# A change to a kernel

A Trainium2 kernel in Tile. Each change is traced through the code before it is run; then its result is given, and at the end why.

## The inputs

From the reference program:

~~~python
D_MODEL = 1024
BATCH = 1
SEQ = 512
DEPTH = 2
GRID_W = 64
CTX_LEN = 256
HEAD_DIM = 64
H_ATT = 6
H_KV = 2
H_RET = 4
H_SSD = 6
SSD_GROUPS = 2
SSD_STATE = 128
SSD_CONV = 5
D_ATT = H_ATT * HEAD_DIM
D_KV = H_KV * HEAD_DIM
D_RET = H_RET * HEAD_DIM
D_SSD = H_SSD * HEAD_DIM
D_XBC = D_SSD + 2 * SSD_GROUPS * SSD_STATE
D_MIX = D_ATT + D_RET + D_SSD
D_FF = 4 * D_MODEL
IN_SPLITS = (D_ATT, D_KV, D_KV, D_RET, D_RET, D_RET, D_RET, D_SSD, D_XBC, 2 * H_SSD)
D_IN = sum(IN_SPLITS)
Q_BLOCK = 128
CHUNK = 128
ROPE_THETA = 10000.0
EPS = 1e-6
F32 = jnp.float32
kernel_name = 'hybrid_parallel_heads_dit_block'
_first_inputs = setup_inputs
_narrow_inputs = setup_inputs
~~~

The reference program's inputs, by name, type and shape:

~~~text
x: float32 [1, 512, 1024]
c: float32 [1, 1024]
ctx: float32 [1, 256, 1024]
c_ctx: float32 [1024]
w_mod: float32 [2, 1024, 6144]
b_mod: float32 [2, 6144]
norm_g: float32 [2, 4, 1024]
w_in: float32 [2, 1024, 2956]
w_out: float32 [2, 1024, 1024]
q_norm_g: float32 [2, 64]
k_norm_g: float32 [2, 64]
ret_decay_logit: float32 [2, 2, 4]
ret_gn_g: float32 [2, 256]
ret_gn_b: float32 [2, 256]
ssd_conv_w: float32 [2, 5, 896]
ssd_conv_b: float32 [2, 896]
ssd_dt_bias: float32 [2, 2, 6]
ssd_a_log: float32 [2, 2, 6]
ssd_d: float32 [2, 6]
ssd_norm_g: float32 [2, 384]
w_ff1: float32 [2, 1024, 4096]
w_ff2: float32 [2, 4096, 1024]
~~~

## The kernel

This version passes the check below. Parts that the changes do not touch are left out, as marked.

~~~python
from contextlib import ExitStack
import numpy as np
import concourse.bass as bass
import concourse.tile as tile
from concourse import mybir
from concourse._compat import with_exitstack
F32 = mybir.dt.float32
F32R = mybir.dt.float32r
F16 = mybir.dt.float16
I32 = mybir.dt.int32
BF16 = mybir.dt.bfloat16
AF = mybir.ActivationFunctionType
ALU = mybir.AluOpType
AX = mybir.AxisListType
PSUM = bass.MemoryType.PSUM
DRAM = bass.MemoryType.DRAM
D = 1024
SEQ = 512
CTX = 256
TOK = SEQ + CTX
DEPTH = 2
KC = D // 128
FF = 4 * D
GRID_W = 64
THETA = 10000.0
EPS = 1e-6
C_ID, C_TU, C_TL, C_COS, C_SIN, C_END = 0, 128, 256, 384, 640, 896
STRIP = 1152
QA, KA, VA, QR, KR, VR, GR, Z0, XBC, DT0 = 0, 384, 512, 640, 896, 1152, 1408, 1664, 2048, 2944
R_B, R_G, R_CW, R_CB, R_SG, R_END = 0, 48, 80, 115, 122, 125
P_QG, P_KG, P_DTB, P_AL, P_RD, P_SD, P_END = 0, 64, 128, 140, 152, 160, 166
# ... lines 32 to 50 left out
def bc(ap, axis, n):
    a = ap.unsqueeze(axis)
    shape = list(a.shape)
    shape[axis] = n
    return a.broadcast_to(shape)
# ... lines 56 to 85 left out
):
    nc = tc.nc
    V, S, G, T = nc.vector, nc.scalar, nc.gpsimd, nc.tensor
    def dump(name, ap):
        if dbg is not None and name in dbg:
            nc.sync.dma_start(dbg[name], ap)
    cp = ctx.enter_context(tc.tile_pool(name="cp", bufs=1))
    sm = ctx.enter_context(tc.tile_pool(name="sm", bufs=2))
    wp = ctx.enter_context(tc.tile_pool(name="wp", bufs=1))
    pp = ctx.enter_context(tc.tile_pool(name="pp", bufs=2, space=PSUM))
    dp = ctx.enter_context(tc.tile_pool(name="dp", bufs=1, space=DRAM))
    def pA(shape, name):
        return pp.tile(shape, F32, tag="pa", name=name)
    def pB(shape, name):
        return pp.tile(shape, F32, tag="pb", name=name)
    def pC(shape, name):
        return pp.tile(shape, F32, tag="pc", name=name)
    cst = cp.tile([128, C_END], F32, name="cst")
    nc.sync.dma_start(cst, cst_d)
    ident = cst[:, C_ID : C_ID + 128]
    triu = cst[:, C_TU : C_TU + 128]
    tril = cst[:, C_TL : C_TL + 128]
    cosv = cst[:, C_COS : C_COS + 256].rearrange("p (t d) -> p t d", t=4)
    sinv = cst[:, C_SIN : C_SIN + 256].rearrange("p (t d) -> p t d", t=4)
    strip = cp.tile([128, STRIP], F16, name="strip")
    nc.sync.dma_start(strip, strip_d)
    ones = cp.tile([128, 1], F32, name="ones")
    G.memset(ones, 1.0)
    zero = cp.tile([1, 2], BF16, name="zero")
    G.memset(zero, 0.0)
    onehot = cp.tile([128, 12], F32R, name="onehot")
    V.tensor_tensor(onehot, cst[:, C_ID : C_ID + 12], cst[:, C_ID + 32 : C_ID + 44], ALU.add)
    def transpose(o, i):
        T.transpose(o, i, ident[: i.shape[0], : i.shape[0]])
    def rsqrt(y, xin, n):
        h = sm.tile([128, n], F32, tag="rq_h", name="rq_h")
        t = sm.tile([128, n], F32, tag="rq_t", name="rq_t")
        i = sm.tile([128, n], I32, tag="rq_i", name="rq_i")
        V.tensor_single_scalar(i, xin.bitcast(I32), 1, ALU.arith_shift_right)
        V.tensor_scalar(y.bitcast(I32), i, -1.0, float(0x5F3759DF), ALU.mult, ALU.add)
        V.tensor_scalar(h, xin, -0.5, None, ALU.mult)
        for _ in range(3):
            if n == 1:
                V.scalar_tensor_tensor(t, y, h, y, ALU.mult, ALU.mult)
            else:
                V.tensor_tensor(t, y, y, ALU.mult)
                V.tensor_tensor(t, t, h, ALU.mult)
            V.scalar_tensor_tensor(y, t, 1.5, y, ALU.add, ALU.mult)
    def softplus(y, xin, n):
        e = sm.tile([128, n], F32, tag="sp_e", name="sp_e", bufs=1)
        s = sm.tile([128, n], F32, tag="sp_s", name="sp_s", bufs=1)
        q = sm.tile([128, n], F32, tag="sp_q", name="sp_q", bufs=1)
        V.scalar_tensor_tensor(e, xin, -1.0, xin, ALU.mult, ALU.min)
        S.activation(e, e, AF.Exp)
        V.tensor_scalar(s, e, 2.0, None, ALU.add)
        V.reciprocal(s, s)
        V.tensor_tensor(s, s, e, ALU.mult)
        V.tensor_tensor(q, s, s, ALU.mult)
        V.tensor_scalar(e, q, 2.0 / 17, 2.0 / 15, ALU.mult, ALU.add)
        for k in (13, 11, 9, 7, 5, 3, 1):
            V.tensor_tensor(e, e, q, ALU.mult)
            V.tensor_scalar(e, e, 2.0 / k, None, ALU.add)
        V.tensor_tensor(e, e, s, ALU.mult)
        V.scalar_tensor_tensor(y, xin, 0.0, e, ALU.max, ALU.add)
    def wraw(src, shape, name):
        r = wp.tile([128, 1024], F32, tag="wr", name=f"wr_{name}", bufs=3)
        v = r[:, : shape[1] * shape[2]].rearrange("p (a b) -> p a b", a=shape[1])
        for s_ap, c0, n0 in src:
            nc.sync.dma_start(v[:, :, c0 : c0 + n0], s_ap)
        return v
    def wunit(src, shape, name, lo_eng=None, pool=None):
        h = (pool or wp).tile([128, 2048], F32R, tag="wh", name=f"wh_{name}", bufs=1 if pool else 3)
        l = (pool or wp).tile([128, 2048], F32R, tag="wl", name=f"wl_{name}", bufs=1 if pool else 3)
        A, n = shape[1], shape[2]
        hv = h[:, : A * n].rearrange("p (a b) -> p a b", a=A)
        lv = l[:, : A * n].rearrange("p (a b) -> p a b", a=A)
        step = A if A * n <= 1024 else A // 2
        for a0 in range(0, A, step):
            r = wraw(src(a0, step), (128, step, n), f"{name}_{a0}")
            S.activation(hv[:, a0 : a0 + step], r, AF.Copy)
            (lo_eng or V).tensor_tensor(lv[:, a0 : a0 + step], r, hv[:, a0 : a0 + step].bitcast(F32), ALU.subtract)
        return hv, lv
    def wcols(w, k0, cols):
        return lambda a0, an: [(krows(w, k0 + a0, an, c, n), o, n) for c, o, n in cols]
    def krows(w, k0, kn, c0, cn):
        return w[k0 * 128 : (k0 + kn) * 128, c0 : c0 + cn].rearrange("(k p) n -> p k n", p=128)
    crow = sm.tile([16, 128], F32, tag="crow", name="crow", bufs=1)
    nc.sync.dma_start(crow[0:8], c[0].rearrange("(k p) -> k p", p=128))
    nc.sync.dma_start(crow[8:16], c_ctx.rearrange("(k p) -> k p", p=128))
    cps = pC([128, 16], "cps")
    transpose(cps, crow)
    craw = sm.tile([128, 16], F32, tag="craw", name="craw")
    cth = sm.tile([128, 16], F32, tag="cth", name="cth")
    S.activation(craw, cps, AF.Copy, scale=0.5)
    S.activation(cth, craw, AF.Tanh)
    csil = cp.tile([128, KC, 2], F32, name="csil")
    V.scalar_tensor_tensor(csil.rearrange("p k v -> p v k"), cth.rearrange("p (v k) -> p v k", v=2), 1.0,
                           craw.rearrange("p (v k) -> p v k", v=2), ALU.add, ALU.mult)
    chl = cp.tile([128, KC, 4], F32R, name="chl")
    V.tensor_copy(chl[:, :, 0:4:2], csil)
    V.tensor_tensor(chl[:, :, 1:4:2], csil, chl[:, :, 0:4:2].bitcast(F32), ALU.subtract)
    grow = [dp.tile([2, 2, D], F32, name=f"grow{l}") for l in range(DEPTH)]
    pcol = [cp.tile([128, R_END], F32, name=f"pcol{l}") for l in range(DEPTH)]
    abc = [cp.tile([128, 4, KC, 2], F32, name=f"abc{l}") for l in range(DEPTH)]
    def load_pcol(l):
        r = sm.tile([R_END, 128], F32, tag="prow", name=f"prow{l}", bufs=1)
        v = lambda ap: ap.rearrange("(k p) -> k p", p=128)
        for r0, n, ap in (
            (R_B, 48, b_mod[l]),
            (R_G, 32, norm_g[l].rearrange("a b -> (a b)")),
            (R_CB, 7, conv_b[l]),
            (R_SG, 3, ssd_norm_g[l]),
        ):
            nc.sync.dma_start(r[r0 : r0 + n], v(ap))
        nc.sync.dma_start(r[R_CW : R_CW + 35], conv_w[l].rearrange("s (k p) -> (s k) p", p=128))
        q = pC([128, R_END], f"pps{l}")
        transpose(q, r)
        S.activation(pcol[l], q, AF.Copy)
        V.tensor_scalar(pcol[l][:, R_CW : R_CB + 7], pcol[l][:, R_CW : R_CB + 7], 0.5, None, ALU.mult)
    def mod_cols(l, sec, q, nrow):
        which = sec // 2
        k0 = 4 * (sec % 2)
        o = pC([128, 4, nrow], f"mps{l}_{sec}")
        for k in range(4):
            transpose(o[:, k, :], q[:, k * 128 : (k + 1) * 128])
        t = sm.tile([128, 2, 4], F32, tag="mc_t", name=f"mc{l}_{sec}")
        tk = t.rearrange("p s k -> p k s")
        boff = R_B + 4 * sec
        bcol = bc(pcol[l][:, boff : boff + 4], 2, 2)
        if nrow == 2:
            V.tensor_tensor(tk, o, bcol, ALU.add)
        else:
            u = sm.tile([128, 4, 4], F32, tag="mc_u", name=f"mu{l}_{sec}")
            S.activation(u, o, AF.Copy)
            V.tensor_tensor(tk, u[:, :, 0:4:2], u[:, :, 1:4:2], ALU.add)
            V.tensor_tensor(tk, tk, bcol, ALU.add)
        g0 = R_G + {0: 0, 1: 0, 2: 8, 3: 0, 4: 16, 5: 24}[which] + k0
        gcol = pcol[l][:, g0 : g0 + 4]
        if which in (0, 3):
            V.tensor_copy(abc[l][:, 1 if which == 0 else 3, k0 : k0 + 4, :], tk)
        elif which in (1, 4):
            V.scalar_tensor_tensor(abc[l][:, 0 if which == 1 else 2, k0 : k0 + 4, :], tk, 1.0, bc(gcol, 2, 2),
                                   ALU.add, ALU.mult)
        else:
            V.tensor_tensor(t, t, bc(gcol, 1, 2), ALU.mult)
            o = pC([8, 128], f"gps{l}_{sec}")
            transpose(o, t.rearrange("p s k -> p (s k)"))
            r = sm.tile([8, 128], F32, tag="grow", name=f"grow{l}_{sec}")
            S.activation(r, o, AF.Copy)
            for st in range(2):
                dst = grow[l][which // 3, st, k0 * 128 : (k0 + 4) * 128]
                nc.sync.dma_start(dst.rearrange("(k p) -> k p", p=128), r[4 * st : 4 * st + 4])
    def mod_exact(l, sec, raw):
        q = pB([2, 512], f"mq{l}_{sec}")
        for k in range(KC):
            v = raw(f"m{l}_{sec}_{k}")
            nc.sync.dma_start(v, w_mod[l, k * 128 : (k + 1) * 128, sec * 512 : (sec + 1) * 512])
            T.matmul(q, csil[:, k, :], v, start=k == 0, stop=k == KC - 1)
            yield
        r = sm.tile([4, 512], F32, tag="mrow", name=f"mr{l}_{sec}", bufs=1)
        S.activation(r[0:2], q, AF.Copy)
        mod_cols(l, sec, r[0:2], 2)
    def mod_split(l, sec, pool=None):
        q = pB([4, 512], f"mq{l}_{sec}")
        for u in range(4):
            if pool is None:
                if u % 2 == 0:
                    hu, lu = wunit(wcols(w_mod[l], 2 * u, [(sec * 512, 0, 512)]), (128, 4, 512), f"m{l}_{sec}_{u}", G)
                h, lo = hu[:, 2 * (u % 2) : 2 * (u % 2) + 2], lu[:, 2 * (u % 2) : 2 * (u % 2) + 2]
            else:
                h = pool.tile([128, 2, 512], F32R, tag="mh", name=f"mh{l}_{sec}_{u}")
                lo = pool.tile([128, 2, 512], F32R, tag="ml", name=f"ml{l}_{sec}_{u}")
                r = wraw(wcols(w_mod[l], 0, [(sec * 512, 0, 512)])(2 * u, 2), (128, 2, 512), f"m{l}_{sec}_{u}")
                S.activation(h, r, AF.Copy)
                V.tensor_tensor(lo, r, h.bitcast(F32), ALU.subtract)
            for k in range(2):
                for w in (h, lo):
                    T.matmul(q, chl[:, 2 * u + k, :], w[:, k, :], start=(u == 0 and k == 0 and w is h),
                             stop=(u == 3 and k == 1 and w is lo))
            if u < 3:
                yield
        r = sm.tile([4, 512], F32, tag="mrow", name=f"mr{l}_{sec}", bufs=1)
        S.activation(r, q, AF.Copy)
        mod_cols(l, sec, r, 4)
        yield
    def gate_row(pool, l, which, stream):
        g = pool.tile([128, D], F32, tag="gate", name=f"gr{l}{which}{stream}")
        nc.sync.dma_start(g, grow[l][which, stream].partition_broadcast(128))
        return g
    def norm_stat(src, junk):
        ss = sm.tile([128, 1], F32, tag="nss", name="nss")
        rs = sm.tile([128, 1], F32, tag="nrs", name="nrs")
        S.activation(junk, src, AF.Square, accum_out=ss)
        V.tensor_scalar(ss, ss, 1.0 / D, EPS, ALU.mult, ALU.add)
        rsqrt(rs, ss, 1)
        return rs
    def modulate(q, xv, tt, l, which, hT, lo_eng=None):
        st = 0 if tt < 4 else 1
        for k in range(KC):
            A = abc[l][:, 2 * which, k, st : st + 1]
            B = abc[l][:, 2 * which + 1, k, st : st + 1]
            if k >= KC // 2:
                S.activation(xv[:, k, :], q[:, k, :], AF.Identity, bias=B, scale=A)
            else:
                V.tensor_scalar(xv[:, k, :], q[:, k, :], A, B, ALU.mult, ALU.add)
        hi, lo = hT
        S.activation(hi[:, tt], xv, AF.Copy)
        (lo_eng or V).tensor_tensor(lo[:, tt], xv, hi[:, tt].bitcast(F32), ALU.subtract)
    def norm_tile(src, xh, tt, l, which, hT, lo_eng=None):
        rs = norm_stat(src, xh)
        S.activation(xh, src, AF.Copy, scale=rs)
        q = pA([128, KC, 128], "nps")
        for k in range(KC):
            transpose(q[:, k, :], xh[:, k * 128 : (k + 1) * 128])
        modulate(q, xh.rearrange("p (k t) -> p k t", k=KC), tt, l, which, hT, lo_eng)
    def mm3(o, a, b, first, last):
        T.matmul(o, a[0], b[0], start=first, stop=False)
        T.matmul(o, a[0], b[1], start=False, stop=False)
        T.matmul(o, a[1], b[0], start=False, stop=last)
    xmid = [dp.tile([TOK, D], F32, name=f"xmid{l}") for l in range(DEPTH)]
    xend = dp.tile([TOK, D], F32, name="xend")
    def rows(ap, tt):
        return ap[tt * 128 : (tt + 1) * 128, :]
    def x_in(l, tt):
        if l == 0:
            return rows(x[0], tt) if tt < 4 else rows(xctx[0], tt - 4)
        return rows(xend, tt)
    def tiles(pool, name, n=6):
        return (pool.tile([128, n, KC, 128], F32R, tag="bigh", name=f"{name}_h"),
                pool.tile([128, n, KC, 128], F32R, tag="bigl", name=f"{name}_l"))
    def big(pool, name, ntok=TOK):
        return (pool.tile([128, KC, ntok], F32R, tag="bigh", name=f"{name}_h"),
                pool.tile([128, KC, ntok], F32R, tag="bigl", name=f"{name}_l"))
    def mixers(l, mp, hT, alloc_mix):
        wc = l < DEPTH - 1
        NQ = 6 if wc else 4
        NT = NQ * 128
        t3 = lambda shape, name, dt=F32: mp.tile(shape, dt, tag="t3", name=f"{name}{l}", bufs=4)
        u3 = lambda shape, name, dt=F32: mp.tile(shape, dt, tag="u3", name=f"{name}{l}", bufs=6)
        n9 = lambda shape, name, dt=F32: mp.tile(shape, dt, tag="n9", name=f"{name}{l}", bufs=2)
        m6 = lambda shape, name, dt=F32: mp.tile(shape, dt, tag="m6", name=f"{name}{l}", bufs=3)
        s1 = lambda shape, name, dt=F32: mp.tile(shape, dt, tag="s1", name=f"{name}{l}", bufs=3)
        par = pars[l]
        qad = dp.tile([TOK, 384], F32, name=f"qad{l}")
        kad = dp.tile([TOK, 128], F32, name=f"kad{l}")
        vad = dp.tile([TOK, 128], F32, name=f"vad{l}")
        qrd = dp.tile([TOK, 256], F32, name=f"qrd{l}")
        krd = dp.tile([TOK, 256], F32, name=f"krd{l}")
        vrd = dp.tile([TOK, 256], F32, name=f"vrd{l}")
        sgd = dp.tile([TOK, 256], F32, name=f"sgd{l}")
        szd = dp.tile([TOK, 384], F32, name=f"szd{l}")
        ssdd = dp.tile([TOK, 384], F32, name=f"ssdd{l}")
        attd = dp.tile([384, TOK], F32, name=f"attd{l}")
        tv = lambda d, n=6: d[0 : n * 128].rearrange("(t p) c -> p t c", p=128)
        v3 = lambda ap: ap.rearrange("p (h d) -> p h d", d=64)
        v4 = lambda ap: ap.rearrange("p (h x d) -> p h x d", x=2, d=32)
        hh, hl = hT
        def tm_group(name, n, cols, nt, consume, banks=(pB,)):
            us = [wunit(wcols(w_in[l], 4 * u, cols), (128, 4, n), f"{name}{l}{u}") for u in range(2)]
            for tt in range(nt):
                q = banks[tt % len(banks)]([128, 512], f"{name}p{l}{tt}")
                for k in range(KC):
                    mm3(q[:, :n], (hh[:, tt, k, :], hl[:, tt, k, :]),
                        (us[k // 4][0][:, k % 4, :], us[k // 4][1][:, k % 4, :]), k == 0, k == KC - 1)
                consume(tt, q)
                yield
        def run(gen, n=99):
            for _ in range(n):
                if next(gen, 0) == 0:
                    break
        def stage(n, name):
            return mp.tile([128, 512], F32, tag="st", name=f"st_{name}{l}", bufs=3)[:, :n]
        def rope(st, t, nh):
            t2 = s1([128, 384], "rp")[:, : nh * 64]
            sv = sinv[:, t].rearrange("p (x d) -> p x d", x=2)
            G.tensor_tensor(v4(t2)[:, :, :, 0:16], v4(st)[:, :, :, 16:32], bc(sv[:, :, 0:16], 1, nh), ALU.mult)
            G.tensor_tensor(v4(t2)[:, :, :, 16:32], v4(st)[:, :, :, 0:16], bc(sv[:, :, 16:32], 1, nh), ALU.mult)
            G.tensor_tensor(v3(st), v3(st), bc(cosv[:, t], 1, nh), ALU.mult)
            G.tensor_tensor(st, st, t2, ALU.add)
        def qk_norm(q, st, t, nh, goff, ms=None):
            n = nh * 64
            late = ms is not None
            if not late:
                ms = sm.tile([128, 8], F32, tag="qk_m", name="qk_m")[:, :nh]
                rs = sm.tile([128, 8], F32, tag="qk_r", name="qk_r")[:, :nh]
            sq = s1([128, 384], "sq")[:, :n]
            S.activation(sq, q, AF.Square)
            S.activation(st, q, AF.Copy)
            V.tensor_reduce(ms, v3(sq), AX.X, ALU.add)
            G.tensor_tensor(v3(st), v3(st), bc(par[:, goff : goff + 64], 1, nh), ALU.mult)
            if t < 4:
                rope(st, t, nh)
            if not late:
                V.tensor_scalar(ms, ms, 1.0 / 64, EPS, ALU.mult, ALU.add)
                rsqrt(rs, ms, nh)
                G.tensor_tensor(v3(st), v3(st), bc(rs, 2, 64), ALU.mult)
        dtr = mp.tile([128, 6, 12], F32, tag="dtr", name=f"dtr{l}")
        def c_kv(t, q):
            st = stage(256, f"kv{t}")
            V.tensor_tensor(dtr[:, t, :], q[:, 256:268], par[:, P_DTB : P_DTB + 12], ALU.add)
            S.activation(st[:, 128:256], q[:, 128:256], AF.Copy)
            qk_norm(q[:, 0:128], st[:, 0:128], t, 2, P_KG)
            nc.sync.dma_start(tv(kad)[:, t, :], st[:, 0:128])
            nc.sync.dma_start(tv(vad)[:, t, :], st[:, 128:256])
        run(tm_group("kv", 268, [(KA, 0, 256), (DT0, 256, 12)], 6, c_kv, (pB, pC)))
        def mod_secs(*secs):
            if l == 0:
                for s in secs:
                    yield from mod_split(0, s)
        def chain(*gens):
            for g in gens:
                yield from g
        mods_gen = mod_secs(*range(4, 10))
        dtv = mp.tile([128, 6, 12], F32, tag="dtv", name=f"dtv{l}")
        la = mp.tile([128, 6, 12], F32, tag="la", name=f"la{l}")
        fcol = mp.tile([128, 6, 64], F32, tag="fcol", name=f"fcol{l}")
        wst = mp.tile([128, 6, 12], F32, tag="wst", name=f"wst{l}")
        dec = mp.tile([128, 6, 12], F32, tag="dec", name=f"dec{l}")
        expf = mp.tile([128, 6, 12], F32, tag="expf", name=f"expf{l}")
        ncol = mp.tile([128, 6, 12], F32, tag="ncol", name=f"ncol{l}")
        frow = u3([128, TOK], "frow", F32R)
        def decays():
            softplus(dtv.rearrange("p a b -> p (a b)"), dtr.rearrange("p a b -> p (a b)"), 72)
            ea = sm.tile([128, 12], F32, tag="ea", name=f"ea{l}")
            S.activation(ea, par[:, P_AL : P_AL + 12], AF.Exp)
            V.scalar_tensor_tensor(la, dtv, -1.0, bc(ea, 1, 6), ALU.mult, ALU.mult)
            lav = la.rearrange("p a b -> p (a b)")
            G.memset(fcol, 0.0)
            q = pC([128, 3, 72], f"cum{l}")
            T.matmul(q[:, 0], triu, lav, start=True, stop=True)
            T.matmul(q[:, 1], tril, lav, start=True, stop=True)
            T.matmul(q[:, 2], ones.broadcast_to([128, 128]), lav, start=True, stop=True)
            qc6 = q.rearrange("p x (a b) -> p x a b", a=6)
            for o in (0, 32):
                S.activation(fcol[:, :, o : o + 6], qc6[:, 0, :, 0:6], AF.Copy)
                S.activation(fcol[:, :, o + 6 : o + 12], qc6[:, 1, :, 6:12], AF.Copy)
            S.activation(dec, qc6[:, 2], AF.Exp)
            S.activation(expf, fcol[:, :, 0:12], AF.Exp)
            V.tensor_tensor(wst, qc6[:, 2], fcol[:, :, 0:12], ALU.subtract)
            S.activation(wst, wst, AF.Exp)
            V.tensor_tensor(wst, wst, dtv, ALU.mult)
            V.tensor_scalar(ncol, fcol[:, :, 0:12], -1.0, None, ALU.mult)
            G.memset(frow[64:128].bitcast(F32), 0.0)
            q = pA([64, TOK], f"frp{l}")
            for t in range(6):
# ... lines 431 to 433 left out
        BT, CT = {}, {}
# ... lines 435 to 438 left out
        def conv_chunk(j):
            on = wc or j < 5
            h, lo = cwu[j]
            cin = t3([128, 776], "cin")
# ... lines 443 to 487 left out
        def ssd_mask(g):
            q = pA([128, 6, 128], f"G{l}{g}")
            for t in range(NQ):
                T.matmul(q[:, t, :], BT[g][:, tcol(t) : tcol(t) + 128], CT[g][:, tcol(t) : tcol(t) + 128], start=True, stop=True)
            gfb[g] = m6([128, 2, 6, 128], f"gfb{g}")
            V.tensor_tensor(gfb[g][:, 0, :NQ], q[:, :NQ], bc(triu, 1, NQ), ALU.mult)
            V.tensor_tensor(gfb[g][:, 1, :NQ], q[:, :NQ], gfb[g][:, 0, :NQ], ALU.subtract)
        mats = {}
        def ssd_head_a(h):
# ... lines 497 to 499 left out
            for d in range(2):
# ... lines 501 to 504 left out
                T.matmul(qv[:, 0:512], oh, frow[:, 0:512], start=True, stop=True)
                if wc:
                    T.matmul(qv[:, 512:768], oh, frow[:, 512:768], start=True, stop=True)
                for t in range(NQ):
# ... lines 509 to 519 left out
        def ssd_head_b(h):
            o = 64 * (h % 2)
            xc = slice((h // 2) * 128, (h // 2 + 1) * 128)
            for t0, t1 in ((0, 4), (4, 6))[: 2 if wc else 1]:
                q = pC([128, t1 - t0, 128], f"yi{l}{h}{t0}")
                for t in range(t0, t1):
                    T.matmul(q[:, t - t0, :], mats[h][:, t, :], xs_tok[:, t, xc], start=True, stop=True)
                yv = y_tok[:, t0:t1, h * 64 : (h + 1) * 64]
                V.tensor_tensor(yv, yv, q[:, :, o : o + 64], ALU.add)
        sst = [mp.tile([128, 6, 64], F32, tag=f"S{d}", name=f"S{l}{d}") for d in range(2)]
        orders = ([4, 5, 0, 1, 2, 3], [5, 4, 3, 2, 1, 0])
        def ssd_state(i):
            for d in range(2):
# ... lines 533 to 536 left out
                if i < 5:
                    vw = s1([128, 6, 64], "vw")
                    G.tensor_tensor(vw, v3(xs_tok[:, t]), bc(wst[:, t, hs], 2, 64), ALU.mult)
                if i > 0 and (wc or t < 4):
                    q = pC([128, 6, 64], f"in{l}{d}{i}")
                    for g in range(2):
# ... lines 543 to 559 left out
        qss = mp.tile([128, 6, 6], F32, tag="qss", name=f"qss{l}")
        qrs = mp.tile([128, 6, 6], F32, tag="qrs", name=f"qrs{l}")
        G.memset(qss, 1.0)
        def c_qa(t, q):
            st = stage(384, f"qa{t}")
            qk_norm(q[:, 0:384], st, t, 6, P_QG, qss[:, t, :])
            nc.sync.dma_start(tv(qad)[:, t, :], st)
        def c_krv(t, q):
            st = stage(512, f"krv{t}")
            S.activation(st, q, AF.Copy)
            if t < 4:
                rope(st[:, 0:256], t, 4)
            nc.sync.dma_start(tv(krd)[:, t, :], st[:, 0:256])
            nc.sync.dma_start(tv(vrd)[:, t, :], st[:, 256:512])
        def c_qg(t, q):
            st = stage(512, f"qg{t}")
            th = s1([128, 384], f"th{t}")[:, 0:256]
            S.activation(st[:, 0:256], q[:, 0:256], AF.Copy)
            S.activation(th, q[:, 256:512], AF.Tanh, scale=0.5)
            S.activation(st[:, 256:512], q[:, 256:512], AF.Copy, scale=0.5)
            V.scalar_tensor_tensor(st[:, 256:512], th, 1.0, st[:, 256:512], ALU.add, ALU.mult)
            nc.sync.dma_start(tv(sgd)[:, t, :], st[:, 256:512])
            if t < 4:
                rope(st[:, 0:256], t, 4)
            nc.sync.dma_start(tv(qrd)[:, t, :], st[:, 0:256])
        def c_z(t, q):
            st = stage(384, f"zt{t}")
            hz = s1([128, 384], f"zh{t}")
            S.activation(st, q[:, 0:384], AF.Tanh, scale=0.5)
            S.activation(hz, q[:, 0:384], AF.Copy, scale=0.5)
            V.scalar_tensor_tensor(st, st, 1.0, hz, ALU.add, ALU.mult)
            nc.sync.dma_start(tv(szd)[:, t, :], st)
# ... lines 592 to 603 left out
        ssq = sm.tile([128, 6], F32, tag="ssq", name=f"ssq{l}")
        rq = sm.tile([128, 6], F32, tag="rqs", name=f"rqs{l}")
# ... lines 606 to 617 left out
        def dup_T(d, h, nt, nm):
            dd = t3([128, 6, 2, 64], f"dd{nm}")
            for j in range(2):
                nc.sync.dma_start(dd[:, :nt, j, :], tv(d, nt)[:, :, h * 64 : (h + 1) * 64])
            q = pA([128, TOK], f"dT{nm}{l}")
            for t in range(nt):
                transpose(q[:, t * 128 : (t + 1) * 128], dd[:, t].rearrange("p a b -> p (a b)"))
            return q[:, : nt * 128]
        def stack_k(d, h, nm):
            q = dup_T(d, h, 6, f"k{nm}")
            k1 = u3([128, TOK], f"k1{nm}", F32R)
            S.activation(k1, q, AF.Copy, scale=0.125)
            V.scalar_tensor_tensor(k1[64:128], q[64:128], 0.125, k1[64:128].bitcast(F32), ALU.mult, ALU.subtract)
            return k1
        def split_q(d, h, nm):
            q = dup_T(d, h, NQ, f"q{nm}")
            qh = u3([128, TOK], f"qh{nm}", F32R)
            ql = u3([128, TOK], f"ql{nm}", F32R)
            S.activation(qh[:, :NT], q, AF.Copy)
            V.tensor_tensor(ql[:, :NT], q, qh[:, :NT].bitcast(F32), ALU.subtract)
            return qh, ql
# ... lines 639 to 648 left out
        def att_prep(h):
            if h % 3 == 0:
                ak[h // 3] = stack_k(kad, h // 3, f"a{h // 3}")
            aq[h] = split_q(qad, h, f"a{h}")
        def att_head(h):
# ... lines 654 to 656 left out
            den = sm.tile([128, 6], F32, tag="den", name=f"den{l}{h}")
            mx = sm.tile([128, 6], F32, tag="mx", name=f"mx{l}{h}")
            odd = h % 2
            main, other = (slice(64, 128), slice(0, 64)) if odd else (slice(0, 64), slice(64, 128))
            for tp in range(NQ // 2):
                k0, nk = (0, 6) if tp < 2 else (4, 2)
                PT = [m6([128, 2, 3, 256], f"PT{h}{tp}{i}", F32R) for i in range(2 if nk == 6 else 1)]
# ... lines 664 to 690 left out
                for kt in range(nk):
                    for j in range(2):
                        T.matmul(o, vat[:, k0 + kt, hk, :], PT[kt // 3][:, j, kt % 3, :], start=kt == 0 and j == 0,
                                 stop=kt == nk - 1 and j == 1)
                f = s1([128, 256], f"fo{h}{tp}")[main]
                S.activation(f, o[other], AF.Copy)
                V.tensor_tensor(f, f, o[main], ALU.add)
                nc.sync.dma_start(attd[h * 64 : (h + 1) * 64, tp * 256 : (tp + 1) * 256], f)
                yield
        lg = sm.tile([128, 8], F32, tag="lg", name=f"lg{l}")
        ng = sm.tile([128, 8], F32, tag="ng", name=f"ng{l}")
        nlg = sm.tile([128, 8], F32, tag="nlg", name=f"nlg{l}")
        lb7 = sm.tile([128, 8], F32, tag="lb7", name=f"lb7{l}")
# ... lines 704 to 708 left out
        def ret_decay_strip(h):
            W = n9([128, 1536], f"W{h}")
# ... lines 711 to 721 left out
        def ret_prep(h):
            rk[h] = stack_k(krd, h, f"r{h}")
            rqq[h] = split_q(qrd, h, f"r{h}")
        def ret_head(h):
            k1 = rk[h]
            qh, ql = rqq[h]
            W = rw[h]
# ... lines 729 to 732 left out
            T.matmul(y.rearrange("p t d -> p (t d)")[:, : NQ * 64], zero[:, 0:1].broadcast_to([1, 128]),
                     zero[:, 0:1].broadcast_to([1, NQ * 64]), start=True, stop=False)
            items = [(kt,) for kt in range(6)] + ([(4, 5)] if wc else [])
            for it in items:
                n = 512 // len(it)
                q = pC([128, 512], f"rs{l}{h}{it[0]}")
                R = stage(512, f"R{h}{it[0]}")
# ... lines 740 to 752 left out
                for j, kt in enumerate(it):
                    for t in range(4) if len(it) == 1 else (4, 5):
                        c0 = t * 128 if len(it) == 1 else j * 256 + (t - 4) * 128
                        T.matmul(y[:, t, :], R[:, c0 : c0 + 128], vrr[:, kt, h * 64 : (h + 1) * 64],
                                 start=False, stop=(it is items[-1] and kt == 5 and t in (NQ - 1, 5)))
                yield
            S.activation(ry[pr][:, :NQ, h % 2, :], y[:, :NQ], AF.Copy)
            if h % 2:
                n2 = 2 * NQ
                y = ry[pr].rearrange("p t h d -> p (t h) d")[:, :n2]
                mu = sm.tile([128, 12], F32, tag="mu", name=f"mu{l}{pr}")[:, :n2]
                var = sm.tile([128, 12], F32, tag="var", name=f"var{l}{pr}")[:, :n2]
                rs = sm.tile([128, 12], F32, tag="grs", name=f"grs{l}{pr}")[:, :n2]
                V.tensor_reduce(mu, y, AX.X, ALU.add)
                V.tensor_scalar(mu, mu, 1.0 / 64, None, ALU.mult)
                V.tensor_tensor(y, y, bc(mu, 2, 64), ALU.subtract)
                sq = t3([128, 12, 64], f"dsq{pr}")
                S.activation(sq[:, :n2], y, AF.Square)
                V.tensor_reduce(var, sq[:, :n2], AX.X, ALU.add)
                V.tensor_scalar(var, var, 1.0 / 64, EPS, ALU.mult, ALU.add)
                rsqrt(rs, var, n2)
                gb = s1([128, 2, 128], f"gb{pr}")
                for i, ap in enumerate((ret_gn_g[l], ret_gn_b[l])):
                    nc.sync.dma_start(gb[:, i], ap[pr * 128 : (pr + 1) * 128].partition_broadcast(128))
                sgt = t3([128, 6, 128], f"sgl{pr}")
                nc.sync.dma_start(sgt[:, :NQ], tv(sgd, NQ)[:, :, pr * 128 : (pr + 1) * 128])
                V.tensor_tensor(y, y, bc(rs, 2, 64), ALU.mult)
                d2 = ry[pr].rearrange("p t h d -> p t (h d)")[:, :NQ]
                G.tensor_tensor(d2, d2, bc(gb[:, 0], 1, NQ), ALU.mult)
                V.tensor_tensor(d2, d2, bc(gb[:, 1], 1, NQ), ALU.add)
                V.tensor_tensor(d2, d2, sgt[:, :NQ], ALU.mult)
                put_tok(3 + pr, d2)
        def put(kc, q, scale=None, lo_eng=None):
            hi = mh[:, kc, :NT]
            S.activation(hi, q, AF.Copy, scale=1.0 if scale is None else scale)
            if scale is None:
                (lo_eng or V).tensor_tensor(ml[:, kc, :NT], q, hi.bitcast(F32), ALU.subtract)
            else:
                V.scalar_tensor_tensor(ml[:, kc, :NT], q, scale, hi.bitcast(F32), ALU.mult, ALU.subtract)
        def put_tok(kc, f):
            q = pA([128, TOK], f"sT{l}{kc}")
            for t in range(NQ):
                transpose(q[:, t * 128 : (t + 1) * 128], f[:, t, :])
            put(kc, q[:, :NT], None if kc < 5 else pcol[l][:, R_SG + kc - 5 : R_SG + kc - 4])
        def put_ssd(j):
            f = t3([128, 6, 128], f"fr{j}")
            nc.sync.dma_start(f[:, :NQ], tv(ssdd, NQ)[:, :, j * 128 : (j + 1) * 128])
            put_tok(5 + j, f)
        def put_att(j):
            f = t3([128, TOK], f"fa{j}")
            nc.sync.dma_start(f[:, :NT], attd[j * 128 : (j + 1) * 128, :NT])
            put(j, f[:, :NT], None, G)
        fill = chain(tm_group("krv", 512, [(KR, 0, 512)], 6, c_krv),
                     tm_group("qg", 512, [(QR, 0, 256), (GR, 256, 256)], NQ, c_qg), mods_gen)
        att_prep(0)
        for h in range(6):
            if h < 5:
                att_prep(h + 1)
            else:
                ret_decay_strip(0)
            for _ in att_head(h):
                run(fill, 1)
        mixT = alloc_mix()
        mh, ml = mixT
        vrr = m6([128, 6, 256], "vrr")
        nc.sync.dma_start(vrr, tv(vrd))
        ret_prep(0)
        puts = [lambda j=j: put_ssd(j) for j in range(3)] + [lambda j=j: put_att(j) for j in range(3)]
        for h in range(4):
            if h < 3:
                ret_decay_strip(h + 1)
                ret_prep(h + 1)
            for i, _ in enumerate(ret_head(h)):
                run(fill, 1)
                if i % 4 == 1 and puts:
                    puts.pop(0)()
        run(fill)
        return mixT
    def wout_phase(l, cpool, mixT, h2T):
        NQ = 6 if l < DEPTH - 1 else 4
        mh, ml = mixT
        order = [5, 6, 7, 0, 1, 2, 3, 4]
        us = [[wunit(wcols(w_out[l], 4 * u, [(half * 512, 0, 512)]), (128, 4, 512), f"o{l}{half}{u}", None,
                     cpool if half == 1 and u == 0 else None) for u in (1, 0)][::-1] for half in range(2)]
        for tt in range(NQ):
            cols = slice(tt * 128, (tt + 1) * 128)
            st = 0 if tt < 4 else 1
            if tt in (0, 4):
                g1 = gate_row(cpool, l, 0, st)
            q = []
            for half in range(2):
                q.append((pB, pC)[tt % 2]([128, 512], f"op{l}{half}{tt}"))
                for i, k in enumerate(order):
                    mm3(q[half], (mh[:, k, cols], ml[:, k, cols]),
                        (us[half][k // 4][0][:, k % 4, :], us[half][k // 4][1][:, k % 4, :]), i == 0, i == KC - 1)
            sandwich(cpool, q, g1, x_in(l, tt), rows(xmid[l], tt), tt, l, 1, h2T, V)
    def sandwich(pool, o, gate, xsrc, xdst, tt, nl, nwhich, hT, eng):
        xt = pool.tile([128, D], F32, tag="xt", name="xt", bufs=2)
        t = pool.tile([128, D], F32, tag="tt", name="tt", bufs=2)
        nc.sync.dma_start(xt, xsrc)
        ss = sm.tile([128, 2], F32, tag="oss", name="oss")
        rs = sm.tile([128, 1], F32, tag="ors", name="ors")
        hv = (slice(0, 512), slice(512, 1024))
        for j in range(2):
            S.activation(t[:, hv[j]], o[j], AF.Square, accum_out=ss[:, j : j + 1])
        V.tensor_tensor(ss[:, 0:1], ss[:, 0:1], ss[:, 1:2], ALU.add)
        V.tensor_scalar(ss[:, 0:1], ss[:, 0:1], 1.0 / D, EPS, ALU.mult, ALU.add)
        rsqrt(rs, ss[:, 0:1], 1)
        for j in range(2):
            V.scalar_tensor_tensor(t[:, hv[j]], o[j], rs, gate[:, hv[j]], ALU.mult, ALU.mult)
        eng.tensor_tensor(xt, xt, t, ALU.add)
        nc.sync.dma_start(xdst, xt)
        if hT is not None:
            norm_tile(xt, t, tt, nl, nwhich, hT, eng)
    def ff_phase(l, fp, h2T, alloc_next):
        wc = l < DEPTH - 1
        NQ = 6 if wc else 4
        NT = NQ * 128
        hh, hl = h2T
        acc = [fp.tile([128, D], F32, tag="acc", name=f"acc{l}{t}", bufs=NQ) for t in range(NQ)]
        NB = FF // 512
        def load_w1(b, v):
            return wunit(wcols(w_ff1[l], 0, [(b * 512 + v * 256, 0, 256)]), (128, 8, 256), f"f{l}{b}{v}")
        w1 = load_w1(0, 0)
        secs = [(0, 10), (0, 11)] + [(1, s) for s in range(12)] if wc else []
        mods_gen = (y for m, s in secs for y in mod_split(m, s, fp))
        for b in range(NB):
            uu = []
            for v in range(2):
                wh, wl = w1 if v == 0 else load_w1(b, 1)
                for fc in range(2):
                    fs = slice(fc * 128, (fc + 1) * 128)
                    q = pA([128, TOK], f"f1{l}{b}{v}{fc}")
                    for t0, t1 in ((0, 512), (512, NT)):
                        if t0 < t1:
                            qv = q[:, t0:t1].rearrange("p (t c) -> p t c", c=128)
                            ts = slice(t0 // 128, t1 // 128)
                            for k in range(KC):
                                mm3(qv, (wh[:, k, fs], wl[:, k, fs]), (hh[:, ts, k, :], hl[:, ts, k, :]),
                                    k == 0, k == KC - 1)
                    r = fp.tile([128, NT], F32, tag="r", name=f"r{l}", bufs=2)
                    uh = fp.tile([128, NT], F32R, tag="uh", name=f"uh{l}", bufs=4)
                    ul = fp.tile([128, NT], F32R, tag="ul", name=f"ul{l}", bufs=4)
                    S.activation(r, q[:, :NT], AF.Relu)
                    G.tensor_tensor(r, r, r, ALU.mult)
                    V.tensor_copy(uh, r)
                    V.tensor_tensor(ul, r, uh.bitcast(F32), ALU.subtract)
                    uu.append((uh, ul))
            w2 = [wunit(wcols(w_ff2[l], b * 4 + v * 2, [(0, 0, 1024)]), (128, 2, 1024), f"g{l}{b}{v}") for v in range(2)]
            if b == NB - 1 and wc:
                hTn = alloc_next()
            qs = {}
            def ff2(tt, fpart):
                cols = slice(tt * 128, (tt + 1) * 128)
                if tt not in qs:
                    qs[tt] = [P([128, 512], f"f2{l}{b}{tt}{half}") for half, P in enumerate((pB, pC))]
                for half in range(2):
                    ns = slice(half * 512, (half + 1) * 512)
                    for f in fpart:
                        mm3(qs[tt][half], (uu[f][0][:, cols], uu[f][1][:, cols]),
                            (w2[f // 2][0][:, f % 2, ns], w2[f // 2][1][:, f % 2, ns]), f == 0, f == 3)
            for tt in range(NQ):
                if tt == 0:
                    ff2(0, (0, 1, 2))
                    ff2(1, (0, 1, 2))
                ff2(tt, (0, 1, 2, 3) if tt > 1 else (3,))
                for half in range(2):
                    ns = slice(half * 512, (half + 1) * 512)
                    if b == 0:
                        V.tensor_copy(acc[tt][:, ns], qs[tt][half])
                    else:
                        V.tensor_tensor(acc[tt][:, ns], acc[tt][:, ns], qs[tt][half], ALU.add)
                if tt == 1 and b < NB - 1:
                    w1 = load_w1(b + 1, 0)
                if wc:
                    next(mods_gen, None)
                    if tt == 5:
                        next(mods_gen, None)
                if b == NB - 1:
                    st = 0 if tt < 4 else 1
                    if tt in (0, 4):
                        g2 = gate_row(fp, l, 1, st)
                    dst = rows(xend, tt) if wc else rows(out[0], tt)
                    sandwich(fp, (acc[tt][:, 0:512], acc[tt][:, 512:1024]), g2, rows(xmid[l], tt), dst, tt, l + 1, 0,
                             hTn if wc else None, G if tt < NQ - 1 else V)
        return hTn if wc else None
    pars = {}
    def load_par(l):
        pars[l] = cp.tile([128, P_END], F32, tag="par", name=f"par{l}")
        for o, n, ap in (
            (P_QG, 64, q_norm_g[l]),
            (P_KG, 64, k_norm_g[l]),
            (P_DTB, 12, dt_bias[l].rearrange("a b -> (a b)")),
            (P_AL, 12, a_log[l].rearrange("a b -> (a b)")),
            (P_RD, 8, ret_decay[l].rearrange("a b -> (a b)")),
            (P_SD, 6, ssd_d[l]),
        ):
            nc.sync.dma_start(pars[l][:, o : o + n], ap.partition_broadcast(128))
    def start(mp, hT):
        raws = [lambda name, tag=tag, n=n: mp.tile([128, 776], F32, tag=tag, name=name, bufs=n)[:, :512]
                for tag, n in (("u3", 6), ("t3", 4))]
        gemv = (y for sec in range(4) for y in mod_exact(0, sec, raws[sec % 2]))
        xT = []
        big9 = [mp.tile([128, 2304], F32, tag="n9", name=f"x9{i}", bufs=2) for i in range(2)]
        big6 = [mp.tile([128, 1536], F32, tag="m6", name=f"x6{i}", bufs=3) for i in range(2)]
        xT = [b[:, o : o + D] for b, o in ((big9[0], 0), (big9[0], D), (big9[1], 0), (big9[1], D), (big6[0], 0), (big6[1], 0))]
        for tt in range(6):
            t = wp.tile([128, D], F32, tag="wr", name=f"x0{tt}", bufs=3)
            nc.sync.dma_start(t, x_in(0, tt))
            for _ in range(5):
                next(gemv, None)
            rs = norm_stat(t, xT[tt])
            V.tensor_scalar(t, t, rs, None, ALU.mult)
            q = pA([128, KC, 128], f"xps{tt}")
            for k in range(KC):
                transpose(q[:, k, :], t[:, k * 128 : (k + 1) * 128])
            qf = q.rearrange("p k t -> p (k t)")
            S.activation(xT[tt][:, 0:512], qf[:, 0:512], AF.Copy)
            V.tensor_copy(xT[tt][:, 512:1024], qf[:, 512:1024])
            if tt == 0:
                load_pcol(0)
                load_par(0)
        for _ in gemv:
            pass
        for tt in range(6):
            xv = xT[tt].rearrange("p (k t) -> p k t", k=KC)
            modulate(xv, xv, tt, 0, 0, hT)
    L = ExitStack()
    pa = L.enter_context(tc.tile_pool(name="pa", bufs=1))
    hT = tiles(pa, "h0")
    with tc.tile_pool(name="m0", bufs=1, side="right") as mp:
        start(mp, hT)
        mixT = mixers(0, mp, hT, lambda: big(pa, "mix0"))
    dump("mix0", mixT[0].bitcast(F32))
    R = ExitStack()
    pr = R.enter_context(tc.tile_pool(name="pr", bufs=1, side="right"))
    h2T = tiles(pr, "h20")
    with tc.tile_pool(name="c0", bufs=1) as cpool:
        wout_phase(0, cpool, mixT, h2T)
    L.close()
    dump("h20", h2T[0].bitcast(F32))
    load_pcol(1)
    load_par(1)
    with tc.tile_pool(name="f0", bufs=1) as fp:
        hT = ff_phase(0, fp, h2T, lambda: tiles(pr, "h1"))
    dump("h1", hT[0].bitcast(F32))
    with tc.tile_pool(name="m1", bufs=1) as mp:
        mixT = mixers(1, mp, hT, lambda: big(pr, "mix1", SEQ))
    dump("mix1", mixT[0].bitcast(F32))
    L = ExitStack()
    pa = L.enter_context(tc.tile_pool(name="pa1", bufs=1))
    h2T = tiles(pa, "h21", 4)
    with tc.tile_pool(name="c1", bufs=1) as cpool:
        wout_phase(1, cpool, mixT, h2T)
    R.close()
    with tc.tile_pool(name="f1", bufs=1, side="right") as fp:
        ff_phase(1, fp, h2T, None)
    L.close()
_INS = ["x", "c", "ctx", "c_ctx", "w_mod", "b_mod", "norm_g", "w_in", "w_out", "q_norm_g", "k_norm_g",
        "ret_decay_logit", "ret_gn_g", "ret_gn_b", "ssd_conv_w", "ssd_conv_b", "ssd_dt_bias", "ssd_a_log",
        "ssd_d", "ssd_norm_g", "w_ff1", "w_ff2"]
def kernel(**inputs):
    import concourse.bacc as bacc
    from concourse.bass_utils import run_bass_kernel_spmd
    nc = bacc.Bacc("TRN2", target_bir_lowering=False, num_devices=1)
    arrays = {f"in_{n}_dram": np.ascontiguousarray(np.asarray(inputs[n])) for n in _INS}
    cst, strip = shape_constants()
    arrays["cst_dram"] = cst
    arrays["strip_dram"] = strip
    aps = [nc.dram_tensor(n, a.shape, mybir.dt.from_np(a.dtype), kind="ExternalInput").ap() for n, a in arrays.items()]
    o = nc.dram_tensor("out_0_dram", (1, SEQ, D), F32, kind="ExternalOutput").ap()
    with tile.TileContext(nc) as tc:
        tile_hybrid_backbone(tc, *aps, o)
    r = run_bass_kernel_spmd(nc, [arrays], core_ids=[0])
    return r.results[0]["out_0_dram"]
~~~

## The check

Each version is built for the chip and then run in the instruction-level simulator with its race detector on. The run must end, and the outputs must be finite and agree with the reference within bounds. A version can fail by a data race, a semaphore race, a deadlock, NaN or inf, wrong values, a read of memory that it has not written, or a refusal by the build. The simulator fills memory that was never written with NaN and refuses most reads of bytes that still belong to an earlier tile. Tile gives a tile its slot at its first write; tiles of one tag take their slots in the order in which the code first writes them, while other ready work may be reordered; a deadlock over slots is found when the kernel is built.

## Change 1, to the kernel above

~~~diff
--- before.py
+++ after.py
@@ -262,12 +262,11 @@
                 for w in (h, lo):
                     T.matmul(q, chl[:, 2 * u + k, :], w[:, k, :], start=(u == 0 and k == 0 and w is h),
                              stop=(u == 3 and k == 1 and w is lo))
-            if u < 3:
-                yield
-        r = sm.tile([4, 512], F32, tag="mrow", name=f"mr{l}_{sec}", bufs=1)
-        S.activation(r, q, AF.Copy)
+            if u == 3:
+                r = sm.tile([4, 512], F32, tag="mrow", name=f"mr{l}_{sec}", bufs=1)
+                S.activation(r, q, AF.Copy)
+            yield
         mod_cols(l, sec, r, 4)
-        yield
     def gate_row(pool, l, which, stream):
         g = pool.tile([128, D], F32, tag="gate", name=f"gr{l}{which}{stream}")
         nc.sync.dma_start(g, grow[l][which, stream].partition_broadcast(128))
~~~

### Trace

1. The diff has one hunk, inside `mod_split`.
   - The `if u < 3:` guard on `yield` goes, so `u` = 0, 1, 2 and 3 each end in a yield.
   - The `mrow` tile `r` (tag "mrow", bufs=1, `[4, 512]`) and its `S.activation(r, q, AF.Copy)` move under `if u == 3`, before that yield.
   - `mod_cols(l, sec, r, 4)` now follows the fourth yield, and the closing yield is gone.
   - Touched: PSUM tag "pb" (`q`), PSUM tag "pc" inside `mod_cols`, `abc[l]`, and `grow[l]` in DRAM. No shape or index changes.

2. Yields per section. Before: three for `u` = 0..2 plus one after `mod_cols`, so four. After: four, the last before `mod_cols`. The call that finishes section s no longer runs its `mod_cols`; the next call does, then continues into section s+1. The question for each driver is whether a further call comes after the last section.

3. Driver in `mixers(0)`: `mods_gen = mod_secs(*range(4, 10))` gives 24 yields, chained after krv (6) and qg (6), 36 in total. It ends with `run(fill)`, which loops up to 99 times until `next(gen, 0) == 0`. A yielded None is not 0, so the loop goes on to exhaustion. The exhausting call runs `mod_cols(0, 9)`. Its writes to `abc[0]` are traced before `wout_phase(0)` reads them. This driver closes at `run(fill)`. Lines 592 to 603 are left out and may call generators, but any earlier advance does not alter the final drain.

4. Driver in `ff_phase(0)`: `secs = [(0, 10), (0, 11)] + [(1, s) for s in range(12)]` is 14 sections, 56 yields. Calls: `next(mods_gen, None)` once per `tt`, plus once more at `tt == 5`, so 7 per block. `NB = FF // 512` = 8, which gives 56 calls.
   - Call 1 runs (0,10) `u`=0. Call 4 runs `u`=3 and the copy, then yields. Call 5 runs `mod_cols(0, 10)`, then (0,11) `u`=0.
   - Call 28 (end of b=3) ends section index 6, (1,4). Call 29 runs `mod_cols(1, 4)`.
   - Call 53 runs `mod_cols(1, 10)` and then (1,11) `u`=0. Call 56 runs (1,11) `u`=3 and the copy, then yields.
   There is no call 57: nothing drains `mods_gen`, and `ff_phase` returns. `mod_cols(1, 11)` is never traced.

5. What `mod_cols(1, 11)` owed: `which = 11 // 2` = 5 and `k0 = 4 * 1` = 4. It takes the else branch, with `dst = grow[l][which // 3, st, k0 * 128 : (k0 + 4) * 128]`, that is `grow[1][1, st, 512:1024]` for both streams. Could another line write it? Section 10 has `k0` = 0 and covers 0:512; sections 4 and 5 write `grow[1][0]`. `mod_exact` is called only for layer 0, sections 0..3. No printed writer remains.

6. Is it read? `ff_phase(1)` at b=7, `tt` = 0 calls `gate_row(fp, 1, 1, 0)`, whose DMA reads `grow[l][which, stream].partition_broadcast(128)`, all 1024 columns. Columns 512:1024 were never written. `sandwich` then multiplies `o[1]` by `gate[:, 512:1024]` and adds the result to `xt`, which goes to `out`. The tile has earlier writers for other parts; only this range is unwritten. The read happens under any schedule.

7. Other deferred results in `ff_phase(0)`: `mod_cols(0, 11)` lands at call 9 (b=1), before `gate_row(fp, 0, 1, st)` at b=7. `abc[1]` indices 0 and 1 come from (1,0)..(1,3), the last at call 25, before the b=7 `sandwich`. These are in time.

8. Slots: does deferral hold a "pb" bank longer? `q` is last read by the copy in the `u` == 3 call, as before, so its lifetime is unchanged. `mrow` with bufs=1 lives until the next call's `mod_cols`; the next `mrow` is first written four calls later. At call 29 the "pc" tiles of `mod_cols` come after `qs[0]` has been evacuated into `acc`. No cycle appears. The Activation copy still reads PSUM and writes SBUF in fp32, which is legal.

9. Weighing: the certain fault is the missing `mod_cols(1, 11)`, 56 calls against a generator now needing 57. The forecast is a refused or poisoned read of never-written `grow[1][1, :, 512:1024]`. Since the simulator fills such bytes with NaN, the report could instead name NaN in `gate` or in the output, but the read comes first.

Verdict before the run: it reads memory that it has not written, or goes out of bounds (chance of passing: 3 in 100).

### Result

The version produced NaN or inf.

~~~text
NonfiniteError: grow1_94 has 65536 nan elements, 50%
~~~

## Trying a fix

Steps 4 to 6 found this. The message's `grow1_94` is `grow[1]`; 65536 elements are the 128 broadcast rows times the 512 columns owed by `mod_cols(1, 11)`, which is 50% of the 128 by 1024 gate read. A final drain in `ff_phase` must supply the missing resume.

~~~diff
--- before.py
+++ after.py
@@ -935,4 +935,6 @@
                     sandwich(fp, (acc[tt][:, 0:512], acc[tt][:, 512:1024]), g2, rows(xmid[l], tt), dst, tt, l + 1, 0,
                              hTn if wc else None, G if tt < NQ - 1 else V)
+        for _ in mods_gen:
+            pass
         return hTn if wc else None
     pars = {}
~~~

The drain makes resume 57, so `mod_cols(1, 11)` writes `grow[1][1, :, 512:1024]` before `gate_row(fp, 1, 1, 0)` reads it. For layer 1 the generator is empty. The extra work takes only `sm` tiles and "pc" tiles, all from pools still open and of tags and sizes that earlier sections already used, so no space total grows; the last `qs` tiles are already evacuated. A second hidden fault in the shifted order of "pc" tiles is the remaining risk, a small one. Chance of passing: 95 in 100.

The patched version passed the check.

The run confirms that one last resume of `mods_gen` supplies the missing half row; the patched version was not run on a chip. The patch cures the fault and keeps the new yield placement. It gives up a little of the interleaving: `mod_cols(1, 11)` is now traced after the last `sandwich`. The drain could also stand in the last block, after the two calls at `tt == 5` and before that `sandwich`, where call 56 ran `mod_cols(1, 11)` before the change.

## Why change 1 failed

The rule, from the code, is that a generator runs the statements after its last yield only on one more call, so a driver that counts its calls needs one call more than there are yields for those statements to run. Before the change `mod_cols` stood ahead of the section's last yield, and call 56 ran it. A chip would be harmed too: by the code, half of the gate row would be whatever DRAM held (not run).

The trace in hindsight. The cause was reached, and steps 4 to 6 decided it. Recounting holds: 36 yields in step 3, calls 9 and 25 in step 7, four calls between `mrow` tiles in step 8. Step 9 expected a refused read first, or "NaN in `gate` or in the output"; the check reported NaN in the source of the read, `grow[1]`. The verdict therefore named the wrong class: the result was NaN or inf, not a refused read of unwritten memory. Step 3 set aside the left-out lines 592 to 603 soundly, since `run(fill)` exhausts the generator. No second fault was named, and the patched version showed none.

To carry over. When a yield in a work generator moves ahead of the statements that store its result, count the driver's `next` calls against the yields plus one, and check each driver for a final drain.
